# A change to a kernel

A Trainium2 kernel in raw Bass. Each change is traced through the code before it is run; then its result is given, and at the end why.

## The inputs

From the reference program:

~~~python
D_MODEL = 1024
BATCH = 1
SEQ = 512
DEPTH = 1
HEAD_DIM = 64
NSA_HEADS = 8
NSA_KV_GROUPS = 2
NSA_HPG = NSA_HEADS // NSA_KV_GROUPS
CMP_BLOCK = 32
CMP_STRIDE = 16
CMP_HIDDEN = 256
SEL_BLOCK = 64
SEL_TOPK = 16
NSA_WINDOW = 512
Q_BLOCK = 128
FORCE_SCORE = 1e6
DIL_GROUPS = ((128, 1), (512, 4), (2048, 16))
DIL_HPG = 4
DIL_HEADS = DIL_HPG * len(DIL_GROUPS)
DIL_BLOCK = 128
D_FF = -(-8 * D_MODEL // (3 * 256)) * 256
NSA_Q = NSA_HEADS * HEAD_DIM
NSA_KV = 3 * 2 * NSA_KV_GROUPS * HEAD_DIM
NSA_GATE = NSA_HEADS * 3
DIL_QKV = 3 * DIL_HEADS * HEAD_DIM
MERGE_GATE = 2 * D_MODEL
IN_SPLITS = tuple(int(c) for c in np.cumsum([NSA_Q, NSA_KV, NSA_GATE, DIL_QKV]))
D_IN = NSA_Q + NSA_KV + NSA_GATE + DIL_QKV + MERGE_GATE
NSA_OUT = NSA_HEADS * HEAD_DIM
DIL_OUT = DIL_HPG * HEAD_DIM
N_ALIBI = NSA_HEADS + DIL_HEADS
EPS = 1e-6
NEG_INF = -1e30
TINY = 1e-30
kernel_name = "hybrid_nsa_dilated_alibi_trunk"
_drawn_inputs = setup_inputs
def setup_inputs(seed: int = 0) -> dict:
    key = jax.random.key(seed)
    ks = jax.random.split(key, 16)
    def nrm(k, shape, fan):
        return jax.random.normal(k, shape, jnp.float32) * (fan ** -0.5)
    def gain(k, shape):
        return 1.0 + 0.01 * jax.random.normal(k, shape, jnp.float32)
    return {
        "x": jax.random.normal(ks[0], (BATCH, SEQ, D_MODEL), jnp.float32),
        "norm_mix": gain(ks[1], (DEPTH, D_MODEL)),
        "w_in": nrm(ks[2], (DEPTH, D_MODEL, D_IN), D_MODEL),
        "pe_k": 0.1 * jax.random.normal(ks[3], (DEPTH, CMP_BLOCK, HEAD_DIM), jnp.float32),
        "pe_v": 0.1 * jax.random.normal(ks[4], (DEPTH, CMP_BLOCK, HEAD_DIM), jnp.float32),
        "w_ck1": nrm(ks[5], (DEPTH, CMP_BLOCK * HEAD_DIM, CMP_HIDDEN), CMP_BLOCK * HEAD_DIM),
        "w_ck2": nrm(ks[6], (DEPTH, CMP_HIDDEN, HEAD_DIM), CMP_HIDDEN),
        "w_cv1": nrm(ks[7], (DEPTH, CMP_BLOCK * HEAD_DIM, CMP_HIDDEN), CMP_BLOCK * HEAD_DIM),
        "w_cv2": nrm(ks[8], (DEPTH, CMP_HIDDEN, HEAD_DIM), CMP_HIDDEN),
        "w_up_nsa": nrm(ks[9], (DEPTH, NSA_OUT, D_MODEL), NSA_OUT),
        "w_up_dil": nrm(ks[10], (DEPTH, DIL_OUT, D_MODEL), DIL_OUT),
        "w_out": nrm(ks[11], (DEPTH, D_MODEL, D_MODEL), D_MODEL),
        "norm_ffn": gain(ks[12], (DEPTH, D_MODEL)),
        "w_ffn_in": nrm(ks[13], (DEPTH, D_MODEL, 2 * D_FF), D_MODEL),
        "w_ffn_out": nrm(ks[14], (DEPTH, D_FF, D_MODEL), D_FF),
        "norm_final": gain(ks[15], (D_MODEL,)),
    }
def setup_inputs(seed=0):
    import zlib
    import numpy as np
    out = dict(_drawn_inputs(seed))
    spreads = {}
    factors = {'norm_mix': 8.0, 'pe_k': 8.0, 'pe_v': 10.514, 'norm_ffn': 33.077, 'norm_final': 32.717}
    for name, (base, spread) in spreads.items():
        noise = np.random.default_rng([zlib.crc32(name.encode()), seed]).standard_normal(out[name].shape)
        drawn = base * np.exp(spread * noise) if base else spread * noise
        out[name] = __import__('jax').numpy.asarray(drawn.astype(out[name].dtype))
    for name, factor in factors.items():
        out[name] = (out[name] * factor).astype(out[name].dtype)
    return out
~~~

## The kernel

This version passes the check below. Parts that the changes do not touch are left out, as marked.

~~~python
from contextlib import ExitStack
import concourse.bass as bass
from concourse import mybir
F32 = mybir.dt.float32
F32R = mybir.dt.float32r
I32 = mybir.dt.int32
ALU = mybir.AluOpType
ACT = mybir.ActivationFunctionType
AX = mybir.AxisListType
P = 128
D = 1024
S = 512
KC = D // P
TT = S // P
HD = 64
NH = 8
NG = 3
DIL = (1, 4, 16)
FF = 2816
FT = FF // P
CMP = 32
PP = 16
CH = 256
EPS = 1e-6
NEG = -1e30
TINY = 1e-30
QSCALE = HD ** -0.5
SLOPE = [2.0 ** (-8.0 * k / 20) for k in range(1, 21)]
SLOPE_DIL = [SLOPE[0:4], SLOPE[4:8], SLOPE[16:20]]
SLOPE_NSA = SLOPE[8:16]
C_Q, C_KC, C_KS, C_VS, C_KW, C_VW = 0, 512, 768, 896, 1024, 1152
C_QB, C_GM = 1304, 3608
VA_N = 280
U_CMP, U_QB, U_KB, U_VB, U_QA, U_KA, U_VA, U_GM, U_UP, U_WO, U_IN, U_OUT = 0, 1, 4, 7, 10, 12, 13, 14, 22, 26, 30, 52
N_UNITS = U_OUT + FT // 2
SLOT = KC * VA_N
TILES = [(u, a) for u in range(U_UP) for a in range(4 if u in (7, 8, 9, 13) else 2)]
FIRST_TILE = {u: TILES.index((u, 0)) for u in range(U_UP)}
LAST_TILE = {u: max(n for n, t in enumerate(TILES) if t[0] == u) for u in range(U_UP)}
Q_OFF = [0, 128, 384, 768]
S_PLACE = [(1, 384), (2, 0), (1, 0), (0, 0)]
K_OFF = [0, 512, 1024, 896]
K_PLACE = [(3, 0), (4, 0), (5, 0), (4, 384)]
B_OFF = [0, 128, 384, 640]
B_PLACE = [(1, 256), (0, 0), (0, 256), (1, 0)]
def schedule():
    jobs = [("tile", n) for n in range(FIRST_TILE[U_QB + 2] + 1)]
    jobs += [("cmp_hidden", 0), ("tile", FIRST_TILE[U_QB + 2] + 1), ("cmp_kv", 0)]
    jobs += [("tile", n) for n in range(FIRST_TILE[U_KB], FIRST_TILE[U_QA])]
    tile = iter(range(FIRST_TILE[U_QA], len(TILES)))
    for m in range(6):
        jobs += [("dil_scores", m), ("tile", next(tile))]
    jobs += [("tile", next(tile)), ("tile", next(tile)), ("dil_merge", 0), ("tile", next(tile)), ("tile", next(tile))]
    for m in range(6):
        jobs.append(("dil_turn", m))
        if m:
            jobs.append(("dil_out", m - 1))
        jobs.append(("dil_scores", 6 + m))
    jobs += [("dil_out", 5), ("dil_merge", 1), ("cmp_scores", 0), ("tile", next(tile)), ("dil_turn", 6),
             ("cmp_scale", 0), ("tile", next(tile)), ("dil_turn", 7), ("dil_out", 6), ("cmp_turn", 0)]
    for m in range(8, 12):
        jobs += [("dil_turn", m), ("dil_out", m - 1)]
    jobs += [("dil_out", 11)]
    for n in range(4 * 4):
        jobs.append(("scores", n))
        if n:
            jobs.append(("turn", n - 1))
        if n not in (4, 8, 12, 15):
            jobs.append(("tile", next(tile)))
        if n:
            jobs.append(("out", n - 1))
    jobs += [("turn", 15), ("tile", next(tile)), ("out", 15), ("tile", next(tile))]
    return jobs
SCHEDULE = schedule()
NSA_FROM = SCHEDULE.index(("scores", 0))
TILE_BANK = {}
for _at, (_job, _n) in enumerate(SCHEDULE):
    if _job == "tile":
        TILE_BANK[_n] = 4 + _n if _n < 2 else 7 if _at > NSA_FROM else 6 + _n % 2
def by_act(n):
    return U_VB <= TILES[n][0] < U_QA or TILES[n][0] == U_VA
def evac_count(n):
    return sum(by_act(v) == by_act(n) for v in range(LAST_TILE[U_CMP] + 1, n + 1))
# ... lines 84 to 93 left out
def raw_count(u):
    return 16 * sum(unit_parts(v)[0] for v in range(u % 2, u + 1, 2))
def trunk(nc, x, norm_mix, w_in, pe_k, pe_v, w_ck1, w_ck2, w_cv1, w_cv2, w_up_nsa, w_up_dil,
          w_out, norm_ffn, w_ffn_in, w_ffn_out, norm_final, out, scratch):
    with ExitStack() as ctx:
        def sem(name):
            return ctx.enter_context(nc.semaphore(name))
        def at(name, shape, offset, dt=F32):
            return nc.alloc_sbuf_tensor_at(name, [P, *shape], dt, offset=offset)
        A = BASE
        E = A + 32768
        Fo = E + 26624
        B = Fo + 10240
        C = B + 6 * 4 * SLOT
        Dd = C + 16384
        G = Dd + 36864
        H = G + 4 * 4400
# ... lines 111 to 114 left out
        qa = at("qa", [4, S], C)
        ka = at("ka", [2, S], C + 8192)
        va = at("va", [TT, 256], C + 12288)
# ... lines 118 to 125 left out
        dp = at("dil_p", [2, 1920], E)
        dbias = at("dil_bias", [4, 512], E + 15360)
        nbias = at("nsa_bias", [2, S], H + 14464)
        sp = at("probs", [2, 1280], E + 16384)
        cbias = at("cmp_bias", [TT, NH, CMP], H + 4096)
        yhi, ylo = (at(f"y_{k}", [6, S], E + o, F32R) for k, o in (("hi", 0), ("lo", 12288)))
        pt = at("probs_t", [2, 1280], Fo)
        ident = at("ident", [P], G)
        dist = at("dist", [S], G + 512, I32)
# ... lines 135 to 139 left out
        pc_t = at("pc_t", [2, S], G + 7168)
        hs = at("hs", [4, 2 * CMP], G + 11264)
        kc = at("kc", [2 * CMP], G + 12288)
        vc = at("vc", [2, HD], G + 12544)
        w2k = at("w2k", [2, 2, HD], G + 13056)
        w2v = at("w2v", [2, HD], G + 14080)
        crows = at("crows", [P], G + 14592)
# ... lines 147 to 164 left out
        ya = at("ya", [4, S], H)
# ... lines 166 to 180 left out
        ps = [ctx.enter_context(nc.psum_tensor(f"bank{i}", [P, 512], F32)) for i in range(8)]
# ... lines 182 to 192 left out
        tile_ready, tile_evac_act, tile_evac_dve = (sem(k) for k in ("tile_ready", "tile_evac_act", "tile_evac_dve"))
        gm_tanh = sem("gm_tanh")
        cmp_tile_ready, blk_ready, h_ready, h_tanh, hs_ready = (
            sem(k) for k in ("cmp_tile_ready", "blk_ready", "h_ready", "h_tanh", "hs_ready"))
        kv_ready, kv_evac = sem("kv_ready"), sem("kv_evac")
# ... lines 198 to 200 left out
        dp_ready, dt_ready, dt_evac_act, dt_evac_dve, do_ready, do_evac = (
            sem(k) for k in ("dp_ready", "dt_ready", "dt_evac_act", "dt_evac_dve", "do_ready", "do_evac"))
        cs_ready, cs_added, cs_sub, cs_exp, cp_ready, ct_ready, ct_evac = (
            sem(k) for k in ("cs_ready", "cs_added", "cs_sub", "cs_exp", "cp_ready", "ct_ready", "ct_evac"))
        gate_tanh, gate_ready = sem("gate_tanh"), sem("gate_ready")
        s_ready, s_max, s_exp, p_ready, t_ready, t_evac_act, t_evac_dve, o_ready, y_evac = (
            sem(k) for k in ("s_ready", "s_max", "s_exp", "p_ready", "t_ready", "t_evac_act", "t_evac_dve",
                             "o_ready", "y_evac"))
        y_hi, y_lo = sem("y_hi"), sem("y_lo")
        ab_ready, m_sum, m_hi, m_lo = (sem(k) for k in ("ab_ready", "m_sum", "m_hi", "m_lo"))
        wo_ready, x2_sum, x2_ss, h_turned, h_hi, h_lo = (
# ... lines 212 to 216 left out
        def slot_view(ring, u, k, n):
            return ring[u % 2][:, 0:k * n].rearrange("p (k n) -> p k n", k=k)
# ... lines 219 to 225 left out
            if u < U_IN - 1:
                return w_used, u - U_WO + 1
            return wo_ready, 2 * TT
        block = ctx.enter_context(nc.Block())
        @block.sync
        def _(sp_):
            w_in_v = w_in[0].rearrange("(k p) n -> p k n", p=P)
# ... lines 233 to 342 left out
        def _(pool):
            steps = [0]
            def link(ins):
                steps[0] += 1
                ins.then_inc(pool_step, 1)
                pool.wait_ge(pool_step, steps[0])
            link(pool.memset(ident[:], 0.0))
            pool.affine_select(out=ident[:], in_=ident[:], compare_op=ALU.not_equal, fill=1.0, base=0,
                               pattern=[[-1, P]], channel_multiplier=1).then_inc(consts_ready, 1)
            pool.iota(dist[:], [[-1, S]], base=384, channel_multiplier=1).then_inc(consts_ready, 1)
            link(pool.memset(cmask[:], 0.0))
            link(pool.affine_select(out=cmask[:], in_=cmask[:], compare_op=ALU.is_ge, fill=NEG, base=384,
                                    pattern=[[-1, S]], channel_multiplier=1))
            pool.affine_select(out=mask0[:], in_=cmask[:, 256:512], compare_op=ALU.is_ge, fill=NEG, base=0,
                               pattern=[[1, 256]], channel_multiplier=-1).then_inc(consts_ready, 1)
            pool.iota(distc[:], [[P, TT], [-16, CMP]], base=-31, channel_multiplier=1).then_inc(consts_ready, 1)
            link(pool.memset(maskc[:], 0.0))
            pool.affine_select(out=maskc[:], in_=maskc[:], compare_op=ALU.is_ge, fill=NEG, base=-31,
                               pattern=[[P, TT], [-16, CMP]], channel_multiplier=1).then_inc(consts_ready, 1)
        @block.scalar
        def _(act):
# ... lines 364 to 381 left out
            def turned_hi(k):
                act.wait_ge(n_turned, k + 1)
                act.activation(nhi[:, k, :], ps[k % 4][:], ACT.Copy, scale=cvec[:, k:k + 1]).then_inc(n_hi, 1)
# ... lines 385 to 394 left out
            def tile(n):
                u, a = TILES[n]
                if a == 0:
                    split_hi(u + 1)
                if u == U_CMP:
                    return
                b = ps[TILE_BANK[n]]
                if u >= U_GM:
                    act.wait_ge(tile_evac_dve, evac_count(n))
                    f = 2 * (u - U_GM) + a
                    act.activation(gm[:, f, :], gm[:, f, :], ACT.Tanh, scale=0.5).then_inc(gm_tanh, 1)
                elif by_act(n):
                    act.wait_ge(tile_ready, n - 1)
                    if u == U_VB:
                        act.wait_ge(r_in, 32)
                    if u == U_VA:
                        act.activation(gate[:, a, :], b[:, 256:VA_N], ACT.Tanh, scale=rhalf[:, 0, a:a + 1]).then_inc(gate_tanh, 1)
                    dst = va[:, a, :] if u == U_VA else vb[:, u - U_VB, a, :]
                    r_ = st[:, 3, a:a + 1] if u in (U_VB, U_VA) else rcol[:, a:a + 1]
                    act.activation(dst, b[:, 0:256], ACT.Copy, scale=r_).then_inc(tile_evac_act, 1)
            def compress():
                act.wait_ge(h_ready, 1)
                act.activation(th[:], ps[2][:, 0:256], ACT.Tanh, scale=0.5).then_inc(h_tanh, 1)
# ... lines 418 to 421 left out
            def nsa_exps(n):
                act.wait_ge(s_max, n + 1)
                exps(sp[:, n % 2, :], [(Q_OFF[i], Q_OFF[i] + P * (i + 1)) for i in range(TT)],
                     [ust[:, n % 2, 0, i:i + 1] for i in range(TT)],
                     [ust[:, n % 2, 1, i:i + 1] for i in range(TT)], s_exp)
            def y_split_hi(part):
                if part == 0:
                    act.wait_ge(do_evac, 12)
                    act.wait_ge(s_max, 16)
                    act.wait_ge(t_ready, 48)
                    act.copy(yhi[:, 4:6, :], yb[:]).then_inc(y_hi, 1)
                    act.wait_ge(y_evac, 3)
                    act.copy(yhi[:, 0:3, :], ya[:, 0:3, :]).then_inc(y_hi, 1)
                else:
                    act.wait_ge(y_evac, 4)
                    act.copy(yhi[:, 3, :], ya[:, 3, :]).then_inc(y_hi, 1)
            for job, n in SCHEDULE:
                if job == "tile":
# ... lines 440 to 451 left out
                elif job == "dil_turn":
                    act.wait_ge(dt_ready, 2 * n + 1)
                    if n >= 2:
                        act.wait_ge(do_ready, n - 1)
                    act.copy(pt[:, n % 2, 0:512], ps[2][:]).then_inc(dt_evac_act, 1)
                elif job == "cmp_scores":
                    act.wait_ge(cs_sub, 1)
                    act.activation(sc[:], sc[:], ACT.Exp).then_inc(cs_exp, 1)
                elif job == "cmp_turn":
                    for g in range(2):
                        act.wait_ge(ct_ready, g + 1)
                        act.copy(pc_t[:, g, :], ps[g][:]).then_inc(ct_evac, 1)
                elif job == "scores" and n == 0:
                    nsa_exps(0)
                elif job == "turn":
                    if n >= 2:
                        act.wait_ge(o_ready, n - 1)
                    act.wait_ge(t_ready, 3 * n + 1)
                    act.copy(pt[:, n % 2, 0:512], ps[3][:])
                    act.wait_ge(t_ready, 3 * n + 3)
                    act.copy(pt[:, n % 2, 1024:1280], ps[5][:, 0:256]).then_inc(t_evac_act, 1)
                    if n < 15:
                        nsa_exps(n + 1)
                    else:
                        y_split_hi(0)
                elif job == "out" and n % 4 == 3:
                    act.wait_ge(o_ready, n + 1)
                    act.copy(ya[:, n // 4, :], ps[6][:]).then_inc(y_evac, 1)
                    if n == 15:
                        y_split_hi(1)
            for f in range(KC):
                if f % 2 == 0:
                    split_hi(U_UP + f // 2 + 1)
                act.wait_ge(m_sum, f + 1)
                act.copy(mhi[:, f, :], mt[:, f % 2, 2, :]).then_inc(m_hi, 1)
            for u in range(U_WO + 1, U_IN + 1):
                split_hi(u)
# ... lines 489 to 532 left out
        def _(dve):
            steps = [0]
            def link(ins):
                steps[0] += 1
                ins.then_inc(dve_step, 1)
                dve.wait_ge(dve_step, steps[0])
            def split_lo(u):
                dve.wait_ge(hi_done, u + 1)
                n = unit_parts(u)[1]
                dve.tensor_tensor(wlo[u % 2][:, 0:n], raw[u % 2][:, 0:n], whi[u % 2][:, 0:n].bitcast(F32),
                                  ALU.subtract).then_inc(lo_done, 1)
# ... lines 544 to 578 left out
            def dil_bias():
                dve.wait_ge(consts_ready, 5)
                m2i = mask2[:].bitcast(I32)
                link(dve.tensor_scalar(m2i, dist[:, 384:512], 3, None, ALU.bitwise_and))
                link(dve.tensor_scalar(mask2[:], m2i, 0.0, NEG, ALU.is_gt, ALU.mult))
                link(dve.tensor_tensor(mask2[:], mask2[:], cmask[:, 384:512], ALU.add))
                for h in range(4):
                    for g, (a, b, mask) in enumerate(((0, 256, mask0[:]), (256, 384, cmask[:, 384:512]), (384, 512, mask2[:]))):
                        ins = dve.scalar_tensor_tensor(
                            out=dbias[:, h, a:b], in0=dist[:, 512 - (b - a):512],
                            scalar=-SLOPE_DIL[g][h] * min(DIL[g], 4), in1=mask, op0=ALU.mult, op1=ALU.add)
                link(ins)
            def cmp_bias():
                for h in range(NH):
                    ins = dve.scalar_tensor_tensor(out=cbias[:, :, h, :], in0=distc[:], scalar=-SLOPE_NSA[h],
                                                   in1=maskc[:], op0=ALU.mult, op1=ALU.add)
                link(ins)
            def nsa_bias(h):
                link(dve.scalar_tensor_tensor(out=nbias[:, h // 4, :], in0=dist[:], scalar=-SLOPE_NSA[h],
                                              in1=cmask[:], op0=ALU.mult, op1=ALU.add))
            def tile(n):
                u, a = TILES[n]
                if a == 0:
                    split_lo(u + 1)
                if u == U_CMP:
                    if a == 0:
                        link(dve.memset(blk[0][:], 0.0))
                        link(dve.memset(blk[1][:], 0.0))
                    dve.wait_ge(cmp_tile_ready, a + 1)
                    if a == 0:
                        dve.wait_ge(r_in, 32)
                    link(dve.tensor_tensor(ctmp[:, a, :], ps[4 + a][:], rrow[:], ALU.mult))
                    for g in range(2):
                        for s in range(2):
                            rows = slice(HD * s, HD * s + HD)
                            src = ctmp[HD * g:HD * g + HD, a, :].rearrange("p (c q s) -> p s q c", q=8, s=2)[:, s]
                            code = cvec[rows, 16 + PP * a:32 + PP * a].rearrange("p (b q) -> p b q", q=8)
                            for b in range(2):
                                ins = dve.tensor_tensor(
                                    blk[a][rows, 8 * b:8 * b + 8, g, 0:31], src[:, :, b:b + 31],
                                    code[:, b, :].unsqueeze(2).to_broadcast([HD, 8, 31]), ALU.add)
                    ins.then_inc(blk_ready, 1)
                elif u == U_VA:
                    dve.wait_ge(gate_tanh, a + 1)
                    dve.tensor_scalar(gate[:, a, :], gate[:, a, :], 0.5, 0.5, ALU.mult, ALU.add).then_inc(gate_ready, 1)
                elif not by_act(n):
                    dve.wait_ge(tile_ready, n - 1)
                    src, row = ps[TILE_BANK[n]][:], rrow[:]
                    if u < U_VB:
                        g = (u - U_QB) % 3
                        dst = (qb if u < U_KB else kb)[:, 2 * g + a, :]
                        if g:
                            dst = dst.rearrange("p (r t) -> p r t", r=4)
                            src, row = (v.rearrange("p (t r) -> p r t", r=4) for v in (src, row))
                    elif u < U_KA:
                        dst = qa[:, 2 * (u - U_QA) + a, :]
                    elif u == U_KA:
                        dst = ka[:, a, :]
                    else:
                        dst = gm[:, 2 * (u - U_GM) + a, :]
                    scale = QSCALE if u < U_KB or U_QA <= u < U_KA else 1.0
                    dve.scalar_tensor_tensor(out=dst, in0=src, scalar=scale, in1=row,
                                             op0=ALU.mult, op1=ALU.mult).then_inc(tile_evac_dve, 1)
            def compress():
                dve.wait_ge(h_tanh, 1)
                dve.scalar_tensor_tensor(out=hs[:].rearrange("p a b -> p (a b)"), in0=th[:], scalar=1.0,
                                         in1=ps[2][:, 0:256], op0=ALU.add, op1=ALU.mult).then_inc(hs_ready, 1)
            def cmp_kv():
                link(dve.memset(kc[:], 0.0))
                dve.wait_ge(kv_ready, 1)
                for g in range(2):
                    rows, cols = slice(HD * g, HD * g + HD), slice(CMP * g, CMP * g + CMP)
                    ins = dve.tensor_scalar(kc[rows, cols], ps[3][rows, cols], 0.5, None, ALU.mult)
                ins.then_inc(kv_evac, 1)
                dve.wait_ge(kv_ready, 2)
                dve.tensor_scalar(vc[:].rearrange("p g d -> p (g d)"), ps[3][:, 128:256], 0.5, None, ALU.mult).then_inc(kv_evac, 1)
                dil_bias()
                cmp_bias()
                nsa_bias(0)
                nsa_bias(4)
            def dil_scores(n):
                m = n % 6
                g, hh = m // 2, m % 2
                h = 2 * (n // 6) + hh
                dve.wait_ge(ds_ready, n + 1)
                if n >= 6:
                    dve.wait_ge(dt_ready, 2 * (n - 6) + 2)
                if n >= 2:
                    dve.wait_ge(ds_exp, n - 1)
# ... lines 668 to 753 left out
                link(dve.tensor_tensor(cst[:, 1].rearrange("p (i h) -> p i h", i=TT), c0, g0[:, :, :, 0], ALU.mult))
                dve.tensor_tensor(s3, s3, cst[:, 1].unsqueeze(2).to_broadcast([P, 32, CMP]),
                                  ALU.mult).then_inc(cp_ready, 1)
            def scores(n):
                j, b, g = n // 4, n // 2 % 2, n % 2
                h = j + 4 * g
                dve.wait_ge(s_ready, n + 1)
                if n == 0:
                    dve.wait_ge(dt_ready, 24)
                if n >= 2:
                    dve.wait_ge(t_ready, 3 * (n - 1))
                for i in range(TT):
                    bank, c = S_PLACE[i]
                    w = P * (i + 1)
                    ins = dve.tensor_tensor_reduce(
                        sp[:, n % 2, Q_OFF[i]:Q_OFF[i] + w], ps[bank][:, c:c + w], nbias[:, g, 384 - P * i:512],
                        1.0, NEG, ALU.add, ALU.max, umx[:, n % 2, i:i + 1])
                link(ins)
                dve.tensor_scalar(ust[:, n % 2, 0, :], umx[:, n % 2, :], -1.0, None, ALU.mult).then_inc(s_max, 1)
            def scale(n):
                j, b, g = n // 4, n // 2 % 2, n % 2
                h = j + 4 * g
                dve.wait_ge(s_exp, n + 1)
                link(dve.reciprocal(ust[:, n % 2, 2, :], ust[:, n % 2, 1, :]))
                link(dve.tensor_tensor(ust[:, n % 2, 3, :], ust[:, n % 2, 2, :], gate[:, :, 3 * h + 1 + b], ALU.mult))
                for i in range(TT):
                    q = sp[:, n % 2, Q_OFF[i]:Q_OFF[i] + P * (i + 1)]
                    ins = dve.tensor_scalar(q, q, ust[:, n % 2, 3, i:i + 1], None, ALU.mult)
                ins.then_inc(p_ready, 1)
            def turn(n):
                if n >= 2:
                    dve.wait_ge(o_ready, n - 1)
                dve.wait_ge(t_ready, 3 * n + 2)
                dve.tensor_copy(pt[:, n % 2, 512:1024], ps[4][:]).then_inc(t_evac_dve, 1)
            def y_split_lo(part):
                for k in ((0, 1), (2,))[part]:
                    a, b, src = ((4, 6, yb[:]), (0, 3, ya[:, 0:3, :]), (3, 4, ya[:, 3:4, :]))[k]
                    dve.wait_ge(y_hi, k + 1)
                    dve.tensor_tensor(ylo[:, a:b, :], src, yhi[:, a:b, :].bitcast(F32), ALU.subtract).then_inc(y_lo, 1)
            for job, n in SCHEDULE:
                if job == "tile":
# ... lines 795 to 818 left out
                        scale(n + 1)
                    else:
                        y_split_lo(0)
                elif job == "out" and n == 15:
                    y_split_lo(1)
                elif job == "out" and n % 4 in (1, 2) and n < 12:
                    nsa_bias(n // 4 + 1 + 4 * (n % 4 - 1))
            for f in range(KC):
                if f % 2 == 0:
                    split_lo(U_UP + f // 2 + 1)
                dve.wait_ge(ab_ready, f + 1)
                if f == 0:
                    dve.wait_ge(gm_tanh, 2 * KC)
                if f >= 2:
                    dve.wait_ge(m_hi, f - 1)
# ... lines 834 to 918 left out
        def _(pe):
            def split_product(dst, w, x_, start, stop):
                pe.matmul(dst, w[0], x_[0], start=start, stop=False)
                pe.matmul(dst, w[0], x_[1], start=False, stop=False)
                return pe.matmul(dst, w[1], x_[0], start=False, stop=stop)
# ... lines 924 to 944 left out
                return n_[:, k, :].rearrange("p (t r) -> p r t", r=4)[:, a]
            def tile_evacuated(n):
                pe.wait_ge(tile_evac_act if by_act(n) else tile_evac_dve, evac_count(n))
            def tile(n):
                u, a = TILES[n]
                if a == 0 and n:
                    pe.wait_ge(hi_done, u + 1)
                    pe.wait_ge(lo_done, u + 1)
                bank = TILE_BANK[n]
                before = [v for v in range(2, n) if TILE_BANK[v] == bank]
                if before:
                    tile_evacuated(before[-1])
                natural = U_VB <= u < U_QA or u == U_VA
                w = [slot_view(r, u, KC, VA_N if u == U_VA else 256) for r in (whi, wlo)]
                for k in range(KC):
                    if n == 0:
                        if k % 4 == 0:
                            pe.wait_ge(lo_done if k else first_lo, 1)
                        pe.wait_ge(n_lo, k + 1)
                        if k < 4:
                            turn_x(k + 4)
                    if natural:
                        g = 0 if u == U_VA else u - U_VB
                        cols = VA_N if u == U_VA else 256
                        ins = split_product(ps[bank][:, 0:cols], [token_cols(v, k, g, a) for v in (nhi, nlo)],
                                            [v[:, k, :] for v in w], k == 0, k == KC - 1)
                    else:
                        wk = [v[:, k, P * a:P * a + P] for v in w]
                        ins = split_product(ps[bank][:], wk, (nhi[:, k, :], nlo[:, k, :]), k == 0, k == KC - 1)
                ins.then_inc(cmp_tile_ready if u == U_CMP else tile_ready, 1)
            def compress():
                for kv in range(2):
                    pe.wait_ge(wck_in[kv], 16)
                    pe.wait_ge(blk_ready, kv + 1)
                    for m in range(2):
                        o = ps[2][:, 64 * (2 * kv + m):64 * (2 * kv + m) + 64]
                        for q in range(PP):
                            ins = pe.matmul(o, wck[kv][:, q, P * m:P * m + P], blk[kv][:, q].rearrange("p g c -> p (g c)"),
                                            start=(q == 0), stop=(q == PP - 1))
                ins.then_inc(h_ready, 1)
            def cmp_kv():
                pe.wait_ge(w2_in, 48)
                pe.wait_ge(hs_ready, 1)
                for m in range(2):
                    ins = pe.matmul(ps[3][:, 0:64], w2k[:, m].rearrange("p r d -> p (r d)"), hs[:, m, :],
                                    start=(m == 0), stop=(m == 1))
                ins.then_inc(kv_ready, 1)
                pe.wait_ge(kv_evac, 1)
                for g in range(2):
                    for r in range(4):
                        for m in range(2):
                            ins = pe.matmul(ps[3][32 * r:32 * r + 32, 128 + HD * g:128 + HD * g + HD],
                                            hs[:, 2 + m, CMP * g:CMP * g + CMP], w2v[:, m, :],
                                            start=(m == 0), stop=(m == 1))
                ins.then_inc(kv_ready, 1)
            def dil_scores(n):
                m = n % 6
                g, hh, t = m // 2, m % 2, n // 6
                tile_evacuated(LAST_TILE[U_KB + 2])
                if n:
                    pe.wait_ge(ds_max, n)
                rows = slice(HD * hh, HD * hh + HD)
                q, k = qb[rows, 2 * g + t, :], kb[rows, 2 * g + t, :]
                for i in range(TT):
                    lo = P * (i - 1) if g == 0 and i else P * i
                    bank, c = B_PLACE[i] if g == 0 else (0, P * i)
                    ins = pe.matmul(ps[bank][:, c:c + P * (i + 1) - lo], q[:, P * i:P * i + P], k[:, lo:P * (i + 1)],
                                    start=True, stop=True)
                ins.then_inc(ds_ready, 1)
# ... lines 1014 to 1068 left out
                                           sc[:, i, 4 * g:4 * g + 4, :].rearrange("p h n -> p (h n)"), ident[:])
                    ins.then_inc(ct_ready, 1)
            def scores(n):
                j, b, g = n // 4, n // 2 % 2, n % 2
                if n == 0:
                    pe.wait_ge(ct_evac, 2)
                else:
                    pe.wait_ge(s_max, n)
                rows = slice(HD * g, HD * g + HD)
                for i in range(TT):
                    bank, c = S_PLACE[i]
                    ins = pe.matmul(ps[bank][:, c:c + P * (i + 1)], qa[rows, j, P * i:P * i + P],
                                    ka[rows, b, 0:P * (i + 1)], start=True, stop=True)
                ins.then_inc(s_ready, 1)
            def turn(n):
                pe.wait_ge(p_ready, n + 1)
                if n:
                    pe.wait_ge(t_evac_act, n)
                    pe.wait_ge(t_evac_dve, n)
                else:
                    pe.wait_ge(do_evac, 12)
                for js in ((0,), (1, 3), (2,)):
                    for j in js:
                        bank, c = K_PLACE[j]
                        for i in range(j, TT):
                            a = Q_OFF[i] + P * j
                            ins = pe.transpose(ps[bank][:, c + P * (i - j):c + P * (i - j) + P],
                                               sp[:, n % 2, a:a + P], ident[:])
                    ins.then_inc(t_ready, 1)
            def out_(n):
                j, b, g = n // 4, n // 2 % 2, n % 2
                pe.wait_ge(t_evac_act, n + 1)
                pe.wait_ge(t_evac_dve, n + 1)
                rows = slice(HD * g, HD * g + HD)
                o = ps[6]
                if b == 0:
                    if n == 0:
                        tile_evacuated(max(v for v in TILE_BANK if TILE_BANK[v] == 6))
                    if n % 4 == 0 and n:
                        pe.wait_ge(y_evac, n // 4)
                    pe.matmul(o[rows, :], vc[CMP * j:CMP * j + CMP, g, :], pc_t[CMP * j:CMP * j + CMP, g, :],
                              start=True, stop=False)
                for k in range(TT):
                    ins = pe.matmul(o[rows, P * k:], va[:, k, 128 * b + HD * g:128 * b + HD * g + HD],
                                    pt[:, n % 2, K_OFF[k]:K_OFF[k] + P * (TT - k)],
                                    start=False, stop=(b == 1 and k == TT - 1))
                ins.then_inc(o_ready, 1)
            for job, n in SCHEDULE:
                if job == "tile":
                    tile(n)
                elif job == "cmp_hidden":
                    compress()
                elif job == "cmp_kv":
# ... lines 1122 to 1230 left out
BASE = 16512
_INS = ['x', 'norm_mix', 'w_in', 'pe_k', 'pe_v', 'w_ck1', 'w_ck2', 'w_cv1', 'w_cv2', 'w_up_nsa', 'w_up_dil',
        'w_out', 'norm_ffn', 'w_ffn_in', 'w_ffn_out', 'norm_final']
def kernel(**inputs):
# ... lines 1235 to 1240 left out
    for name in _INS:
        a = _np.ascontiguousarray(inputs[name])
        arrays[f"in_{name}_dram"] = a
        args.append(nc.dram_tensor(f"in_{name}_dram", a.shape, _mybir.dt.from_np(a.dtype), kind="ExternalInput").ap())
    args.append(nc.dram_tensor("out_0_dram", (1, S, D), F32, kind="ExternalOutput").ap())
    args.append([[nc.dram_tensor(f"scratch_{half}_{k}", (S, 4 if k < 2 else 2), F32, kind="Internal").ap()
                  for k in range(4)] for half in range(2)]
                + [[nc.dram_tensor(f"scratch_r{k}", (S,), F32, kind="Internal").ap() for k in range(2)]])
# ... lines 1249 to 1252 left out
~~~

## The check

Each version is built for the chip and then run in the instruction-level simulator with its race detector on. The run must end, and the outputs must be finite and agree with the reference within bounds. A version can fail by a data race, a semaphore race, a deadlock, NaN or inf, wrong values, a read of memory that it has not written, or a refusal by the build. The simulator fills memory that was never written with NaN and refuses most reads of bytes that still belong to an earlier tile.

## Change 1, to the kernel above

~~~diff
--- before.py
+++ after.py
@@ -41,8 +41,10 @@
 S_PLACE = [(1, 384), (2, 0), (1, 0), (0, 0)]
 K_OFF = [0, 512, 1024, 896]
 K_PLACE = [(3, 0), (4, 0), (5, 0), (4, 384)]
+T_CUTS = [(0, 512), (512, 1024), (1024, 1280)]
 B_OFF = [0, 128, 384, 640]
 B_PLACE = [(1, 256), (0, 0), (0, 256), (1, 0)]
+HALF_TILES = 22
 def schedule():
     jobs = [("tile", n) for n in range(FIRST_TILE[U_QB + 2] + 1)]
     jobs += [("cmp_hidden", 0), ("tile", FIRST_TILE[U_QB + 2] + 1), ("cmp_kv", 0)]
@@ -60,22 +62,34 @@
              ("cmp_scale", 0), ("tile", next(tile)), ("dil_turn", 7), ("dil_out", 6), ("cmp_turn", 0)]
     for m in range(8, 12):
         jobs += [("dil_turn", m), ("dil_out", m - 1)]
-    jobs += [("dil_out", 11)]
-    for n in range(4 * 4):
+    jobs += [("dil_out", 11), ("split_k", 0), ("split_q", 0), ("tile", next(tile))]
+    filled = 0
+    for n in range(2 * NH):
         jobs.append(("scores", n))
         if n:
             jobs.append(("turn", n - 1))
-        if n not in (4, 8, 12, 15):
-            jobs.append(("tile", next(tile)))
+        while filled < HALF_TILES * (n + 1) // (2 * NH):
+            filled += 1
+            if filled % 2:
+                part = next(tile)
+                jobs.append(("tile_begin", part))
+            else:
+                jobs.append(("tile", part))
         if n:
             jobs.append(("out", n - 1))
+        if n % 2 == 0 and n < 2 * NH - 2:
+            jobs.append(("split_q", n // 2 + 1))
+        if n in (0, 6, 7):
+            jobs.append(("split_k", (1, 2, 3)[(0, 6, 7).index(n)]))
+        if n in (0, 1, 7, 8):
+            jobs.append(("split_v", (0, 1, 2, 3)[(0, 1, 7, 8).index(n)]))
     jobs += [("turn", 15), ("tile", next(tile)), ("out", 15), ("tile", next(tile))]
     return jobs
 SCHEDULE = schedule()
 NSA_FROM = SCHEDULE.index(("scores", 0))
 TILE_BANK = {}
 for _at, (_job, _n) in enumerate(SCHEDULE):
-    if _job == "tile":
+    if _job in ("tile", "tile_begin") and _n not in TILE_BANK:
         TILE_BANK[_n] = 4 + _n if _n < 2 else 7 if _at > NSA_FROM else 6 + _n % 2
 def by_act(n):
     return U_VB <= TILES[n][0] < U_QA or TILES[n][0] == U_VA
@@ -126,7 +140,13 @@
         dp = at("dil_p", [2, 1920], E)
         dbias = at("dil_bias", [4, 512], E + 15360)
         nbias = at("nsa_bias", [2, S], H + 14464)
-        sp = at("probs", [2, 1280], E + 16384)
+        qst = at("q_stack", [2, S], E + 8192, F32R)
+        kst = at("k_stack", [2, 2, S], E, F32R)
+        vst = [at(f"v_stack{b}", [TT, 192], o, F32R)
+               for b, o in enumerate((Dd + 32768, G + 11264))]
+        ytmp = at("y_tmp", [S], E + 24576)
+        pthi, ptlo = (at(f"probs_t_{k}", [1280], Fo + o, F32R) for k, o in (("hi", 0), ("lo", 5120)))
+        sp = at("probs", [2, 1280], E + 14336)
         cbias = at("cmp_bias", [TT, NH, CMP], H + 4096)
         yhi, ylo = (at(f"y_{k}", [6, S], E + o, F32R) for k, o in (("hi", 0), ("lo", 12288)))
         pt = at("probs_t", [2, 1280], Fo)
@@ -140,7 +160,7 @@
         pc_t = at("pc_t", [2, S], G + 7168)
         hs = at("hs", [4, 2 * CMP], G + 11264)
         kc = at("kc", [2 * CMP], G + 12288)
-        vc = at("vc", [2, HD], G + 12544)
+        vc = at("vc", [2, 2 * HD], G + 4608)
         w2k = at("w2k", [2, 2, HD], G + 13056)
         w2v = at("w2v", [2, HD], G + 14080)
         crows = at("crows", [P], G + 14592)
@@ -203,9 +223,10 @@
         cs_ready, cs_added, cs_sub, cs_exp, cp_ready, ct_ready, ct_evac = (
             sem(k) for k in ("cs_ready", "cs_added", "cs_sub", "cs_exp", "cp_ready", "ct_ready", "ct_evac"))
         gate_tanh, gate_ready = sem("gate_tanh"), sem("gate_ready")
-        s_ready, s_max, s_exp, p_ready, t_ready, t_evac_act, t_evac_dve, o_ready, y_evac = (
-            sem(k) for k in ("s_ready", "s_max", "s_exp", "p_ready", "t_ready", "t_evac_act", "t_evac_dve",
-                             "o_ready", "y_evac"))
+        s_ready, s_max, s_exp, p_ready, t_ready, t_hi, t_lo, o_ready, y_half, y_evac = (
+            sem(k) for k in ("s_ready", "s_max", "s_exp", "p_ready", "t_ready", "t_hi", "t_lo",
+                             "o_ready", "y_half", "y_evac"))
+        q_hi, q_lo, k_hi, k_lo, v_hi, v_lo = (sem(k) for k in ("q_hi", "q_lo", "k_hi", "k_lo", "v_hi", "v_lo"))
         y_hi, y_lo = sem("y_hi"), sem("y_lo")
         ab_ready, m_sum, m_hi, m_lo = (sem(k) for k in ("ab_ready", "m_sum", "m_hi", "m_lo"))
         wo_ready, x2_sum, x2_ss, h_turned, h_hi, h_lo = (
@@ -226,6 +247,10 @@
             if u < U_IN - 1:
                 return w_used, u - U_WO + 1
             return wo_ready, 2 * TT
+        def rows_of(g):
+            return slice(HD * g, HD * g + HD)
+        def v_columns(b, g):
+            return va[:, :, 128 * b + HD * g:128 * b + HD * g + HD]
         block = ctx.enter_context(nc.Block())
         @block.sync
         def _(sp_):
@@ -430,10 +455,10 @@
                     act.wait_ge(s_max, 16)
                     act.wait_ge(t_ready, 48)
                     act.copy(yhi[:, 4:6, :], yb[:]).then_inc(y_hi, 1)
-                    act.wait_ge(y_evac, 3)
+                    act.wait_ge(y_evac, 7)
                     act.copy(yhi[:, 0:3, :], ya[:, 0:3, :]).then_inc(y_hi, 1)
                 else:
-                    act.wait_ge(y_evac, 4)
+                    act.wait_ge(y_evac, 8)
                     act.copy(yhi[:, 3, :], ya[:, 3, :]).then_inc(y_hi, 1)
             for job, n in SCHEDULE:
                 if job == "tile":
@@ -461,22 +486,46 @@
                     for g in range(2):
                         act.wait_ge(ct_ready, g + 1)
                         act.copy(pc_t[:, g, :], ps[g][:]).then_inc(ct_evac, 1)
+                elif job == "split_q":
+                    if n >= 2:
+                        act.wait_ge(s_ready, 2 * n - 2)
+                    else:
+                        act.wait_ge(dt_ready, 24)
+                    rows = rows_of(n // 4)
+                    act.copy(qst[rows, n % 2, :], qa[rows, n % 4, :]).then_inc(q_hi, 1)
+                elif job == "split_k":
+                    if n >= 2:
+                        act.wait_ge(s_ready, 5 + n)
+                    else:
+                        act.wait_ge(dt_ready, 24)
+                    for half in range(2):
+                        ins = act.copy(kst[rows_of(half), n % 2, 0, :], ka[rows_of(n // 2), n % 2, :])
+                    ins.then_inc(k_hi, 1)
+                elif job == "split_v":
+                    if n >= 2:
+                        act.wait_ge(o_ready, 5 + n)
+                    else:
+                        act.wait_ge(do_ready, 12)
+                    act.copy(vst[n % 2][:, :, HD:2 * HD], v_columns(n % 2, n // 2)).then_inc(v_hi, 1)
                 elif job == "scores" and n == 0:
                     nsa_exps(0)
                 elif job == "turn":
-                    if n >= 2:
-                        act.wait_ge(o_ready, n - 1)
-                    act.wait_ge(t_ready, 3 * n + 1)
-                    act.copy(pt[:, n % 2, 0:512], ps[3][:])
-                    act.wait_ge(t_ready, 3 * n + 3)
-                    act.copy(pt[:, n % 2, 1024:1280], ps[5][:, 0:256]).then_inc(t_evac_act, 1)
+                    if n:
+                        act.wait_ge(o_ready, n)
+                    else:
+                        act.wait_ge(do_ready, 12)
+                    for k, (a, b) in enumerate(T_CUTS):
+                        act.wait_ge(t_ready, 3 * n + k + 1)
+                        act.copy(pthi[:, a:b], ps[3 + k][:, 0:b - a]).then_inc(t_hi, 1)
                     if n < 15:
                         nsa_exps(n + 1)
                     else:
                         y_split_hi(0)
-                elif job == "out" and n % 4 == 3:
+                elif job == "out" and n % 2:
                     act.wait_ge(o_ready, n + 1)
-                    act.copy(ya[:, n // 4, :], ps[6][:]).then_inc(y_evac, 1)
+                    if n > 1:
+                        act.wait_ge(y_evac, n // 2)
+                    act.copy(ytmp[0:HD, :], ps[6][HD:P, :]).then_inc(y_half, 1)
                     if n == 15:
                         y_split_hi(1)
             for f in range(KC):
@@ -594,7 +643,7 @@
                                                    in1=maskc[:], op0=ALU.mult, op1=ALU.add)
                 link(ins)
             def nsa_bias(h):
-                link(dve.scalar_tensor_tensor(out=nbias[:, h // 4, :], in0=dist[:], scalar=-SLOPE_NSA[h],
+                link(dve.scalar_tensor_tensor(out=nbias[:, h % 2, :], in0=dist[:], scalar=-SLOPE_NSA[h],
                                               in1=cmask[:], op0=ALU.mult, op1=ALU.add))
             def tile(n):
                 u, a = TILES[n]
@@ -643,19 +692,20 @@
                 dve.wait_ge(h_tanh, 1)
                 dve.scalar_tensor_tensor(out=hs[:].rearrange("p a b -> p (a b)"), in0=th[:], scalar=1.0,
                                          in1=ps[2][:, 0:256], op0=ALU.add, op1=ALU.mult).then_inc(hs_ready, 1)
+                dil_bias()
+                cmp_bias()
+                nsa_bias(0)
+                nsa_bias(1)
             def cmp_kv():
                 link(dve.memset(kc[:], 0.0))
+                link(dve.memset(vc[:], 0.0))
                 dve.wait_ge(kv_ready, 1)
                 for g in range(2):
                     rows, cols = slice(HD * g, HD * g + HD), slice(CMP * g, CMP * g + CMP)
                     ins = dve.tensor_scalar(kc[rows, cols], ps[3][rows, cols], 0.5, None, ALU.mult)
                 ins.then_inc(kv_evac, 1)
                 dve.wait_ge(kv_ready, 2)
-                dve.tensor_scalar(vc[:].rearrange("p g d -> p (g d)"), ps[3][:, 128:256], 0.5, None, ALU.mult).then_inc(kv_evac, 1)
-                dil_bias()
-                cmp_bias()
-                nsa_bias(0)
-                nsa_bias(4)
+                dve.tensor_scalar(vc[:, :, 0:HD], ps[3][:, 128:256].rearrange("p (g d) -> p g d", g=2), 0.5, None, ALU.mult).then_inc(kv_evac, 1)
             def dil_scores(n):
                 m = n % 6
                 g, hh = m // 2, m % 2
@@ -754,9 +804,27 @@
                 link(dve.tensor_tensor(cst[:, 1].rearrange("p (i h) -> p i h", i=TT), c0, g0[:, :, :, 0], ALU.mult))
                 dve.tensor_tensor(s3, s3, cst[:, 1].unsqueeze(2).to_broadcast([P, 32, CMP]),
                                   ALU.mult).then_inc(cp_ready, 1)
+            def split_q(h):
+                rows, others = rows_of(h // 4), rows_of(1 - h // 4)
+                dve.wait_ge(q_hi, h + 1)
+                dve.tensor_tensor(qst[others, h % 2, :], qa[rows, h % 4, :], qst[rows, h % 2, :].bitcast(F32),
+                                  ALU.subtract).then_inc(q_lo, 1)
+            def split_k(m):
+                rows = rows_of(m // 2)
+                dve.wait_ge(k_hi, m + 1)
+                for half in range(2):
+                    ins = dve.tensor_tensor(kst[rows_of(half), m % 2, 1, :], ka[rows, m % 2, :],
+                                            kst[rows, m % 2, 0, :].bitcast(F32), ALU.subtract)
+                ins.then_inc(k_lo, 1)
+            def split_v(m):
+                v = vst[m % 2]
+                dve.wait_ge(v_hi, m + 1)
+                if m < 2:
+                    dve.tensor_tensor(v[:, :, 2 * HD:], ident[:, 0:HD].unsqueeze(1).to_broadcast([P, TT, HD]),
+                                      ident[:, 0:HD].unsqueeze(1).to_broadcast([P, TT, HD]), ALU.subtract)
+                dve.tensor_tensor(v[:, :, 0:HD], v_columns(m % 2, m // 2), v[:, :, HD:2 * HD].bitcast(F32),
+                                  ALU.subtract).then_inc(v_lo, 1)
             def scores(n):
-                j, b, g = n // 4, n // 2 % 2, n % 2
-                h = j + 4 * g
                 dve.wait_ge(s_ready, n + 1)
                 if n == 0:
                     dve.wait_ge(dt_ready, 24)
@@ -766,13 +834,12 @@
                     bank, c = S_PLACE[i]
                     w = P * (i + 1)
                     ins = dve.tensor_tensor_reduce(
-                        sp[:, n % 2, Q_OFF[i]:Q_OFF[i] + w], ps[bank][:, c:c + w], nbias[:, g, 384 - P * i:512],
+                        sp[:, n % 2, Q_OFF[i]:Q_OFF[i] + w], ps[bank][:, c:c + w], nbias[:, n // 2 % 2, 384 - P * i:512],
                         1.0, NEG, ALU.add, ALU.max, umx[:, n % 2, i:i + 1])
                 link(ins)
                 dve.tensor_scalar(ust[:, n % 2, 0, :], umx[:, n % 2, :], -1.0, None, ALU.mult).then_inc(s_max, 1)
             def scale(n):
-                j, b, g = n // 4, n // 2 % 2, n % 2
-                h = j + 4 * g
+                h, b = n // 2, n % 2
                 dve.wait_ge(s_exp, n + 1)
                 link(dve.reciprocal(ust[:, n % 2, 2, :], ust[:, n % 2, 1, :]))
                 link(dve.tensor_tensor(ust[:, n % 2, 3, :], ust[:, n % 2, 2, :], gate[:, :, 3 * h + 1 + b], ALU.mult))
@@ -781,10 +848,13 @@
                     ins = dve.tensor_scalar(q, q, ust[:, n % 2, 3, i:i + 1], None, ALU.mult)
                 ins.then_inc(p_ready, 1)
             def turn(n):
-                if n >= 2:
-                    dve.wait_ge(o_ready, n - 1)
-                dve.wait_ge(t_ready, 3 * n + 2)
-                dve.tensor_copy(pt[:, n % 2, 512:1024], ps[4][:]).then_inc(t_evac_dve, 1)
+                for k, (a, b) in enumerate(T_CUTS):
+                    dve.wait_ge(t_hi, 3 * n + k + 1)
+                    dve.tensor_tensor(ptlo[:, a:b], ps[3 + k][:, 0:b - a], pthi[:, a:b].bitcast(F32),
+                                      ALU.subtract).then_inc(t_lo, 1)
+            def head_out(h):
+                dve.wait_ge(y_half, h + 1)
+                dve.tensor_tensor(ya[rows_of(h // 4), h % 4, :], ps[6][0:HD, :], ytmp[0:HD, :], ALU.add).then_inc(y_evac, 1)
             def y_split_lo(part):
                 for k in ((0, 1), (2,))[part]:
                     a, b, src = ((4, 6, yb[:]), (0, 3, ya[:, 0:3, :]), (3, 4, ya[:, 3:4, :]))[k]
@@ -819,10 +889,18 @@
                         scale(n + 1)
                     else:
                         y_split_lo(0)
-                elif job == "out" and n == 15:
-                    y_split_lo(1)
-                elif job == "out" and n % 4 in (1, 2) and n < 12:
-                    nsa_bias(n // 4 + 1 + 4 * (n % 4 - 1))
+                elif job == "out" and n % 2:
+                    head_out(n // 2)
+                    if n == 15:
+                        y_split_lo(1)
+                    elif n < 12:
+                        nsa_bias(n // 2 + 2)
+                elif job == "split_q":
+                    split_q(n)
+                elif job == "split_k":
+                    split_k(n)
+                elif job == "split_v":
+                    split_v(n)
             for f in range(KC):
                 if f % 2 == 0:
                     split_lo(U_UP + f // 2 + 1)
@@ -945,7 +1023,7 @@
                 return n_[:, k, :].rearrange("p (t r) -> p r t", r=4)[:, a]
             def tile_evacuated(n):
                 pe.wait_ge(tile_evac_act if by_act(n) else tile_evac_dve, evac_count(n))
-            def tile(n):
+            def tile(n, chunks):
                 u, a = TILES[n]
                 if a == 0 and n:
                     pe.wait_ge(hi_done, u + 1)
@@ -956,7 +1034,7 @@
                     tile_evacuated(before[-1])
                 natural = U_VB <= u < U_QA or u == U_VA
                 w = [slot_view(r, u, KC, VA_N if u == U_VA else 256) for r in (whi, wlo)]
-                for k in range(KC):
+                for k in chunks:
                     if n == 0:
                         if k % 4 == 0:
                             pe.wait_ge(lo_done if k else first_lo, 1)
@@ -971,7 +1049,8 @@
                     else:
                         wk = [v[:, k, P * a:P * a + P] for v in w]
                         ins = split_product(ps[bank][:], wk, (nhi[:, k, :], nlo[:, k, :]), k == 0, k == KC - 1)
-                ins.then_inc(cmp_tile_ready if u == U_CMP else tile_ready, 1)
+                if k == KC - 1:
+                    ins.then_inc(cmp_tile_ready if u == U_CMP else tile_ready, 1)
             def compress():
                 for kv in range(2):
                     pe.wait_ge(wck_in[kv], 16)
@@ -1069,22 +1148,24 @@
                                            sc[:, i, 4 * g:4 * g + 4, :].rearrange("p h n -> p (h n)"), ident[:])
                     ins.then_inc(ct_ready, 1)
             def scores(n):
-                j, b, g = n // 4, n // 2 % 2, n % 2
+                h, b = n // 2, n % 2
                 if n == 0:
                     pe.wait_ge(ct_evac, 2)
                 else:
                     pe.wait_ge(s_max, n)
-                rows = slice(HD * g, HD * g + HD)
+                pe.wait_ge(q_lo, h + 1)
+                pe.wait_ge(k_lo, 2 * (h // 4) + b + 1)
                 for i in range(TT):
                     bank, c = S_PLACE[i]
-                    ins = pe.matmul(ps[bank][:, c:c + P * (i + 1)], qa[rows, j, P * i:P * i + P],
-                                    ka[rows, b, 0:P * (i + 1)], start=True, stop=True)
+                    w = P * (i + 1)
+                    for k in range(2):
+                        ins = pe.matmul(ps[bank][:, c:c + w], qst[:, h % 2, P * i:P * i + P], kst[:, b, k, 0:w],
+                                        start=(k == 0), stop=(k == 1))
                 ins.then_inc(s_ready, 1)
             def turn(n):
                 pe.wait_ge(p_ready, n + 1)
                 if n:
-                    pe.wait_ge(t_evac_act, n)
-                    pe.wait_ge(t_evac_dve, n)
+                    pe.wait_ge(t_lo, 3 * n)
                 else:
                     pe.wait_ge(do_evac, 12)
                 for js in ((0,), (1, 3), (2,)):
@@ -1096,26 +1177,30 @@
                                                sp[:, n % 2, a:a + P], ident[:])
                     ins.then_inc(t_ready, 1)
             def out_(n):
-                j, b, g = n // 4, n // 2 % 2, n % 2
-                pe.wait_ge(t_evac_act, n + 1)
-                pe.wait_ge(t_evac_dve, n + 1)
-                rows = slice(HD * g, HD * g + HD)
+                h, b = n // 2, n % 2
+                g, j = h // 4, h % 4
                 o = ps[6]
                 if b == 0:
                     if n == 0:
                         tile_evacuated(max(v for v in TILE_BANK if TILE_BANK[v] == 6))
-                    if n % 4 == 0 and n:
-                        pe.wait_ge(y_evac, n // 4)
-                    pe.matmul(o[rows, :], vc[CMP * j:CMP * j + CMP, g, :], pc_t[CMP * j:CMP * j + CMP, g, :],
+                    else:
+                        pe.wait_ge(y_evac, h)
+                    pe.matmul(o[:], vc[CMP * j:CMP * j + CMP, g, :], pc_t[CMP * j:CMP * j + CMP, g, :],
                               start=True, stop=False)
+                pe.wait_ge(t_lo, 3 * n + 3)
+                pe.wait_ge(v_lo, 2 * g + b + 1)
                 for k in range(TT):
-                    ins = pe.matmul(o[rows, P * k:], va[:, k, 128 * b + HD * g:128 * b + HD * g + HD],
-                                    pt[:, n % 2, K_OFF[k]:K_OFF[k] + P * (TT - k)],
-                                    start=False, stop=(b == 1 and k == TT - 1))
+                    for c, p_ in ((0, pthi), (HD, ptlo)):
+                        ins = pe.matmul(o[:, P * k:], vst[b][:, k, c:c + P], p_[:, K_OFF[k]:K_OFF[k] + P * (TT - k)],
+                                        start=False, stop=(b == 1 and k == TT - 1 and c == HD))
                 ins.then_inc(o_ready, 1)
+            begun = None
             for job, n in SCHEDULE:
-                if job == "tile":
-                    tile(n)
+                if job == "tile_begin":
+                    tile(n, range(KC // 2))
+                    begun = n
+                elif job == "tile":
+                    tile(n, range(KC // 2 if n == begun else 0, KC))
                 elif job == "cmp_hidden":
                     compress()
                 elif job == "cmp_kv":
~~~

### Trace

1. Hunks in order.
   - `T_CUTS`, `HALF_TILES`: constants.
   - `schedule()`: adds `split_q/k/v` and `tile_begin`; one tile moves before `("scores", 0)`. `TILE_BANK` also accepts `tile_begin`.
   - Buffers: `qst`, `kst`, `ytmp` in E; `vst` at Dd+32768 and G+11264; `pthi/ptlo` over Fo; `sp` to E+14336; `vc` widened to 1024 bytes at G+4608.
   - Semaphores: `t_hi`, `t_lo`, `y_half` and six split ones replace `t_evac_*`.
   - ACT: split jobs, three hi copies per turn, `ytmp` copy from bank 6.
   - DVE: `nsa_bias` slot `h % 2`; bias builds move to `compress()`; `vc` memset; splits; `head_out`.
   - PE: `tile(n, chunks)`, scores from `qst/kst`, output from `vst` and `pthi/ptlo`.

2. Schedule counts. TILES holds 22·2+8 = 52 entries. Tiles 0..25 come first, 26..31 with the first dilated scores, 32..35 around the merge, 36 and 37 around `cmp_scale`, and 38 before scores 0. The loop reaches 22 halves: n=0 gives begin 39, n=1 tile 39, n=2 begin and tile 40, n=15 ends at 22 halves, which is tile 49. Then 50 and 51 remain. All 52 are placed once.

3. Banks. Tile 38 has `_at < NSA_FROM`, so it takes 6 + 38%2 = bank 6. Does it collide with `out_(0)`? That waits `tile_evacuated(max(...))`, now tile 38, which DVE evacuates. Tiles 39 on take bank 7, and 39 waits for 37. Closed.

4. Split tiles. `tile_begin` runs k 0..3 and `tile` runs k 4..7 because `n == begun`; the increment is held to `k == KC - 1`. Other matmuls come between the halves. The Trainium skill's PSUM page states that `first_mm` clears only its own bank, so bank 7 keeps its bits. Only tile 0's `k == 0` uses `first_lo`, and its range is 0..8. For tile 40 (unit 16), `hi_done` 17 comes from tile 38's job. No later job is needed.

5. E in bytes: `kst` 0..8192, `qst` 8192..12288, `sp` 14336..24576, `ytmp` 24576..26624, the region's end. `dp` is 0..15360, so `kst`, `qst` and the first KiB of `sp` overlay it. `split_k` 0, 1 and `split_q` 0, 1 wait `dt_ready, 24`, as does DVE `scores(0)`: 12 jobs times 2 counts. `dbias` at 15360..23552 belongs to earlier DVE work.

6. Do the y splits overwrite live data? `yhi[4:6]` is E+8192..12288, the `qst` bytes. ACT waits `s_max, 16`, which follows `s_ready` 16, so PE has read `qst` and `kst`. `ylo` ends at 24576, over `sp`, behind `t_ready, 48` through `y_hi`. `ytmp` is untouched by it.

7. G and Dd. `vst1` is G+11264..14336, over `hs`, `kc`, the old `vc` place, `w2k` and part of `w2v`; the writer waits `do_ready, 12`, and PE issues those readers before its last dilated output, matmuls completing in program order. `vst0` is Dd+32768..35840. The address lines there are left out; its wait also covers PE's dilated reads. `vc` at 4608..5632 lies between `dist` (end 2560) and `pc_t` (7168). The gap of 4608 fits `cmask` 2048, `mask0` 1024, and `mask2`, `distc`, `maskc` at 512 each. `vc` therefore likely covers a mask. All DVE mask readers except `nsa_bias`'s `cmask` are in `dil_bias` and `cmp_bias`, which now run before `link(dve.memset(vc[:], 0.0))`. With `cmask` first, it ends exactly at 4608. The order itself is not printed.

8. Moved biases. `compress()` waits `h_tanh`, hence `h_ready`, so PE has finished `blk` and `wck`. `dil_bias` keeps `consts_ready, 5`. Between this and the former place PE runs only tile 7 and `cmp_kv`, which reads `w2k`, `w2v` and `hs` in G, away from `dbias` and H.

9. Scores values. Head h has g=h//4: hi in rows g, lo in the other half; `kst[b,0]` holds khi in both halves, `kst[b,1]` klo in both. The two 128-row matmuls give all four products. Bank 1 holds i=0 at 384 and i=2 at 0; the second `start` clears bits only after the first group ended.

10. Slot reuse. `split_q(2)` waits `s_ready, 2`, ending head 0; `split_q(7)` waits 12, ending head 5. `split_k(2)` waits 7, so scores 6, the last g=0 b=0 user; `split_k(3)` waits 8. PE asks `k_lo` 2·(h//4)+b+1: scores 1 needs 2, scores 8 needs 3, all scheduled before. DVE's lo writes follow ACT through `q_hi/k_hi`.

11. Does ACT read `qa` and `ka` after DVE wrote them? Its earlier `tile(36)` and `tile(37)` waited `tile_evac_dve` at counts that include them. `va` is ACT's own write: PE waits for tile 35's `tile_evac_act` before tile 37, and ACT waits `do_ready, 12` afterwards, so a semaphore path exists.

12. Turns. `t_ready` 3n+1..3n+3 mark banks 3, 4, 5; the cuts are 512, 512, 256 wide, matching `K_PLACE`. ACT waits `o_ready, n` before refilling the single `pthi`; n=0 waits `do_ready, 12`. DVE reads each bank only after `t_hi`, so the two engines do not meet in it. PE's next turn waits `t_lo, 3 * n`. The removed DVE `o_ready` wait is carried by `t_hi`.

13. Output values. c=0 multiplies [vlo|vhi] by phi, c=64 multiplies [vhi|0] by plo; 64+128 = 192 fits. Top plus bottom is the product without lo·lo. Zero columns are written at m=0 and m=1 from `ident` minus itself, before `v_lo`. `vc` columns 64..127 are memset, so the first matmul defines all 128 rows of bank 6.

14. `vst` reuse: m=2 waits `o_ready, 7` (out 6, last vst0 user of g=0), m=3 waits 8. Out 8 asks `v_lo` 3, produced in iteration 7.

15. Bank 6 drain. ACT copies rows 64..127 to `ytmp`, then DVE adds rows 0..63 after `y_half`; one PSUM input is legal. `ytmp` refill at n=3 waits `y_evac` 1, and `out_(2h)` waits `y_evac, h`. At turn 15 ACT waits 7, already due from out 13. Part 1 waits 8 after its own `y_half`. No cycle.

16. Bias slots. `nsa_bias(2)` runs at out 1, after DVE scores 2; slot 0's last reader was scores 1 and its next is scores 4. Bias 7 comes at out 11, ahead of scores 14. Agrees with `n // 2 % 2`.

17. Cycle through one iteration: DVE scores(n+1) precedes turn(n), so ACT's exps(n+1) after its copies can finish, then scale(n+1), then PE turn(n+1). PE out(n) needs only `t_lo` 3n+3 and `v_lo`. It advances.

18. Left out in part, and not guessed at: `exps`, `cmp_scores`, `dil_out` and the unprinted addresses. Riskiest is `vc` on mask bytes, closed by the early `dil_bias()`; next is `vst0`, closed by `act.wait_ge(do_ready, 12)`. No printed line leads to a failure, so the forecast is a pass.

Verdict before the run: it passes the check (chance of passing: 81 in 100).

### Result

The version passed the check.

## Why change 1 passed

A near version failed with a data race:

~~~text
RaceCondition: Single-core race (core 0)
READ(y_lo_83) without proper synchronization with prior op WRITE(y_tmp_77) which is Activation instruction #283, but this READ is only synchronized with Activation instructions through #281.
Prior Instruction I-938 : ACT TensorCopy wait:S[y_evac]>=7 out=[dt.float32@y_tmp_77_set:[[512, 64], [1, 512]]] in=[dt.float32@bank6_set+32768:[[512, 64], [1, 512]]]  update:S[y_half]++1
[cut]
~~~

From that version to this one:

~~~diff
--- before.py
+++ after.py
@@ -145,7 +145,7 @@
         vst = [at(f"v_stack{b}", [TT, 192], o, F32R)
                for b, o in enumerate((Dd + 32768, G + 11264))]
-        ytmp = at("y_tmp", [S], E + 12288)
+        ytmp = at("y_tmp", [S], E + 24576)
         pthi, ptlo = (at(f"probs_t_{k}", [1280], Fo + o, F32R) for k, o in (("hi", 0), ("lo", 5120)))
-        sp = at("probs", [2, 1280], E + 16384)
+        sp = at("probs", [2, 1280], E + 14336)
         cbias = at("cmp_bias", [TT, NH, CMP], H + 4096)
         yhi, ylo = (at(f"y_{k}", [6, S], E + o, F32R) for k, o in (("hi", 0), ("lo", 12288)))
~~~

The likeliest place to break is `ytmp`, because its last use overlaps the output split in time. At turn 15 `y_split_lo(0)` writes `ylo[:, 0:3, :]`. Only afterwards, in the `out` 15 job, does ACT run `act.copy(ytmp[0:HD, :], ps[6][HD:P, :])` for head 7, held by `y_evac` 7 and `o_ready` 16. Neither wait covers `y_lo`.

`ylo` spans E+12288 to E+24576. The near version put `ytmp` at E+12288, exactly under `ylo[:, 0, :]`. Its message names that ACT copy (`wait:S[y_evac]>=7`, rows 64 to 127 of `bank6`) and a read of `y_lo` synchronized with ACT only through #281, while the copy is #283. The reader's line is cut; likely it is a later PE operand read. Head 7's partial output would likely replace low parts already stored in partitions 0 to 63; the values are not shown.

Here `ytmp = at("y_tmp", [S], E + 24576)` starts where `ylo` ends, and `sp` moves to E+14336, ending at E+24576, to free those bytes. `sp` does lie under `ylo`, but its last readers are the transposes counted by `act.wait_ge(t_ready, 48)`, which `y_hi` passes on to DVE. The rule comes from code and message: bytes reused by two tensors need an ordering or disjoint ranges.

On a chip. No chip run of this version is shown, and a pass in the simulator leaves that open.

The trace in hindsight. Step 6 decided it: "`ylo` ends at 24576, over `sp`, behind `t_ready, 48` through `y_hi`. `ytmp` is untouched by it." With step 5's bytes (`sp` 14336 to 24576, `ytmp` 24576 to 26624) that closes exactly the overlap the near version had. Step 17 overstates that PE `out(n)` needs only `t_lo` 3n+3 and `v_lo`: an even n also waits `y_evac`, or at n=0 the last tile of bank 6, which steps 15 and 3 cover. Steps 5, 7 and 8 rest partly on left-out lines: the transpose counts, the mask addresses, Dd+32768 and the readers of the masks. Step 18 ranked `vc` and `vst0` as riskiest, while the near failure sat at `ytmp`. The pass settles, for the simulator, the doubts about `vc` over mask bytes and the early bias builds.

To carry over. When a change adds a scratch tensor by fixed offset, compare its byte range with every tensor overlaid later in the region, and check whether the scratch's last write still comes after the overlay's first write.
